# A change to a kernel

A Trainium2 kernel in raw Bass. Each change is traced through the code before it is run; then its result is given, and at the end why.

## The inputs

From the reference program:

~~~python
D_MODEL = 2048
BATCH = 1
SEQ = 256
DEPTH = 1
DILATED_GROUPS = ((128, 1), (512, 4), (2048, 16))
N_ATTN_GROUPS = len(DILATED_GROUPS)
HEADS_PER_GROUP = 4
HEAD_DIM = 128
N_ATTN_HEADS = N_ATTN_GROUPS * HEADS_PER_GROUP
QKV_W = N_ATTN_HEADS * HEAD_DIM
ATTN_OUT = HEADS_PER_GROUP * HEAD_DIM
REL_BUCKETS = 32
REL_MAX_DIST = 2048
D_INNER = 2 * D_MODEL
SSM_HEAD_DIM = 64
SSM_HEADS = D_INNER // SSM_HEAD_DIM
SSM_GROUPS = 8
HEADS_PER_SSM_GROUP = SSM_HEADS // SSM_GROUPS
D_STATE = 128
CONV_K = 4
CHUNK = 128
CONV_DIM = D_INNER + 2 * SSM_GROUPS * D_STATE
D_FF = ((8 * D_MODEL // 3 + 255) // 256) * 256
SPLITS = (QKV_W, QKV_W, QKV_W, D_INNER, CONV_DIM, SSM_HEADS, D_MODEL, D_MODEL)
N_IN = sum(SPLITS)
EPS = 1e-6
BRANCH_WIDTH = D_MODEL // 2
N_BRANCH = 3
PLE_DIM = 256
NORM_EPS = 1e-6
LRU_BLOCK = 64
LRU_BLOCKS = BRANCH_WIDTH // LRU_BLOCK
CONV_WIDTH = 4
LRU_C = 8.0
NSA_HEADS = BRANCH_WIDTH // HEAD_DIM
NSA_KV_HEADS = 2
CMP_BLOCK = 32
CMP_STRIDE = 16
def setup_inputs(seed=0):
    out = dict(first_inputs(seed))
    for name, value in second_inputs(seed + 1).items():
        if name != "x":
            out[name + "_2"] = value
    return out
def setup_inputs(seed=0):
    import zlib
    import numpy as np
    out = dict(_drawn_inputs(seed))
    spreads = {}
    factors = {'b_mod': 3.621,
     'conv_b': 8.0,
     'd_skip': 4.404,
     'ssm_norm_w': 3.161,
     'conv_b_2': 2.744,
     'lru_ba_2': 52.161,
     'lru_bx_2': 22.084,
     'cmp_pos_2': 8.0,
     'nsa_q_gain_2': 8.0,
     'nsa_k_gain_2': 8.0,
     'fox_q_gain_2': 8.0,
     'fox_k_gain_2': 8.0}
    for name, (base, spread) in spreads.items():
        noise = np.random.default_rng([zlib.crc32(name.encode()), seed]).standard_normal(out[name].shape)
        drawn = base * np.exp(spread * noise) if base else spread * noise
        out[name] = jnp.asarray(drawn.astype(out[name].dtype))
    for name, factor in factors.items():
        out[name] = (out[name] * factor).astype(out[name].dtype)
    return out
~~~

## The kernel

This version passes the check below. Parts that the changes do not touch are left out, as marked.

~~~python
from contextlib import ExitStack
import numpy as np
import concourse.bass as bass
from concourse import mybir
F32 = mybir.dt.float32
F32R = mybir.dt.float32r
ALU = mybir.AluOpType
ACT = mybir.ActivationFunctionType
AX = mybir.AxisListType
P = 128
S = 256
D = 2048
# ... lines 13 to 19 left out
PHASES = [
    ("qkv", 36, 36), ("dt", 1, 1), ("gs", 16, 16),
    ("ssm0", 40, 40), ("sp0", 16, 16), ("ssm1", 40, 40), ("sp1", 16, 16),
# ... lines 23 to 29 left out
C0, E0 = {}, {}
_c = _e = 0
for _n, _k, _r in PHASES:
    C0[_n], E0[_n] = _c, _e
# ... lines 34 to 56 left out
def first_and_second_block(nc, w16, w11, wm, cst_d, onehot, xt, pt, wab, cw2, out):
    ctx = ExitStack()
    with ctx:
        BASE = 16512
        CSTB = BASE + 98304
        W = CSTB + 9216
        def sb(name, shape, offset, dt=F32):
            return nc.alloc_sbuf_tensor_at(name, shape, dt, offset=offset)
# ... lines 65 to 81 left out
        sums = sb("sums", [P, 2, 4], CSTB + 7744)
        rsum = sb("rsum", [P, 2, 4], CSTB + 7776)
        cact = sb("cact", [P, 16], CSTB + 7808)
        aneg = sb("aneg", [P, 1], CSTB + 7872)
        nudge = sb("nudge", [P, 8], CSTB + 7904)
        spl = sb("spl", [P, 8], CSTB + 7936)
        rstd = sb("rstd", [P, S], CSTB + 8192)
        def C(name, a=0, n=1):
            return cst[:, CO[name] + a:CO[name] + a + n]
        def Cd(name, a):
            return cst[:, CO[name] + a:CO[name] + a + 1]
        ident = C("ident", 0, 128)
        xT = sb("xT", [P, DT, S], W)
        sqT = sb("sqT", [P, DT, S], W + 16384)
        mraw_a = sb("mraw_a", [P, 4, 4, 512], W + 36864)
        mraw_b = sb("mraw_b", [P, 4, 4, 512], W + 57344)
# ... lines 98 to 104 stand in the diff
        att_lo = sb("att_lo", [P, 4, S], W + 53248, F32R)
        dtr = sb("dtr", [64, S], W + 57344)
        dts = sb("dts", [64, 6, S], W + 58368)
        biasT = sb("biasT", [P, 2, 3, S], W + 75776)
        lgt = sb("lgt", [P, 2, 4, S], W + 81920)
        pT = sb("pT", [P, 2, 8, P], W + 90112)
        ovec = sb("ovec", [P, 2, P], W + 64512)
        gsb = sb("gsb", [P, 8, S], W + 65536)
        gsr = sb("gsr", [P, 8, S], W + 49152)
        brow = sb("brow", [4, 3, 512], W + 98304)
        oneh = sb("oneh", [33, 3, 512], W + 81920)
        y_hi = sb("y_hi", [P, 16, S], W, F32R)
        y_lo = sb("y_lo", [P, 16, S], W + 16384, F32R)
        accS = sb("accS", [P, DT, S], W + 32768)
        Z = W + 57344
        ub = sb("ub", [P, 2, 259], Z)
# ... lines 121 to 191 left out
        accp = ctx.enter_context(nc.psum_tensor("accp", [P, 2, 512], F32))
        pw = ctx.enter_context(nc.psum_tensor("pw", [P, 6, 512], F32))
# ... lines 194 to 197 left out
        bw_d = nc.dram_tensor("bw_d", [4, P, 3 * 512], F32, kind="Internal").ap()
# ... lines 199 to 207 left out
        mod_in = [sem(f"mod_in{j}") for j in range(4)]
        mod_used = sem("mod_used")
# ... lines 210 to 213 left out
        cz_ok = sem("cz_ok")
        macc_ok = sem("macc_ok")
# ... lines 216 to 251 left out
        for name, n in (("sp1", 16), ("ga", 16), ("wo", 16), ("fi", 88), ("fo", 16),
# ... lines 253 to 255 left out
        NMOD1 = 8
        YB = (3, 4, 0, 1)
        B2, _b = {}, 0
        for name, n in (("lx", 8), ("lg", 8), ("mga", 16), ("bf", 1), ("nq", 20), ("ng", 8), ("mgb", 16),
                        ("fx", 24), ("fg", 8), ("mgc", 16)):
            B2[name] = _b
            _b += n
        NSA_N = [0, 2, 4, 6, 12, 16]
        BATCH = [(kind, 4 * g, q) for g in range(2) for q in (1, 0) for kind in range(3)]
        BATCH += [(3, 4 * g, q) for g in range(2) for q in (1, 0)]
        NSA_B = 12
        RIDES = {b: [b + 1] for b in range(1, 7)} | {NSA_B + b: [2 * b, 2 * b + 1] for b in range(4)}
        CLOSED = [n for n, b in enumerate(BATCH) if b[0] >= 2]
        UNITS = [(j, q) for j in range(4) for q in (1, 0)]
        GS = [[3 + 2 * u, 4 + 2 * u] if u < 5 else [8 + u] for u in range(8)]
        MORDER = [0, 4, 1, 5, 2, 6, 3, 7] + list(range(8, 24))
        MSTAGES = [(0, 14, mraw_a, 4), (14, 17, mraw_b, 4), (17, 19, mraw_b, 4), (19, 20, mraw_b, 2), (20, 24, mraw_c, 2)]
        MACC = (macc, macp)
        MPIECE = {}
        for n0, c0, k, per in ((8, 4, 24, 1.25), (14, C0["sp0"] + 4, 12, 1), (17, C0["sp1"] + 4, 8, 1),
                               (19, C0["wo"] + 2, 4, 2), (20, C0["fi"] + 4, 16, 2)):
            for i in range(k):
                MPIECE.setdefault(c0 + int(i * per), []).append(4 * n0 + i)
# ... lines 279 to 286 stand in the diff
                    return buf[:, (m - 4 * a) % ring]
        block = ctx.enter_context(nc.Block())
        @block.sync
        def _(sp):
            sp.dma_start(cst[:, :], cst_d).then_inc(cst_in, 16)
            def piece(m):
                for a, b, _, ring in MSTAGES:
                    if 4 * a <= m < 4 * b and m >= 4:
                        sp.wait_ge(mod_used, max(4 * a, m - ring + 1))
                b = MORDER[m // 4]
                sp.dma_start(mod_slot(m), wm[one(b), m % 4].rearrange("a p k n -> p (a k) n")).then_inc(mod_in[m % 4], 16)
            def load(c):
                if c >= 4:
                    sp.wait_ge(used, 2 * (c - 4) + 2)
                if C0["fo"] <= c < C0["lx"]:
                    n = c - C0["fo"]
# ... lines 303 to 312 left out
            for c in range(1, CHUNKS):
# ... lines 314 to 316 left out
                for m in MPIECE.get(c, ()):
# ... lines 318 to 327 left out
        def _(pool):
            def lo_quarter(n, src):
                pool.wait_ge(quarter_hi, n + 1)
                t = slice(4 * (n % 4), 4 * (n % 4) + 4)
                nc.gpsimd.tensor_tensor(act_lo[:, t, :], src[:, t, :], act_hi[:, t, :].bitcast(F32), ALU.subtract).then_inc(quarter_lo, 1)
# ... lines 333 to 337 left out
        def _(pe):
            def chunk(c, e, rhs, nk=16, start=True, stop=True, n=S):
                if start and e >= 2:
                    pe.wait_ge(evac, e - 1)
                acc = accp[:, e % 2, 0:n]
                pe.wait_ge(lo_done, c + 1)
                for h in range(2):
                    for k in range(8 * h, min(nk, 8 * h + 8)):
# ... lines 346 to 349 left out
                        pe.matmul(acc, wh, xh, start=first, stop=False)
                        pe.matmul(acc, wh, xl, start=False, stop=False)
                        mm = pe.matmul(acc, wl, xh, start=False, stop=last)
                    mm.then_inc(used, 1)
            def acts(k):
                return act_hi[:, k, :], act_lo[:, k, :]
            def mod_block(n):
                pe.wait_ge(macc_ok, n + 1)
                if n:
                    pe.wait_ge(mod_ok, n)
                for j in range(4):
                    mm = pe.matmul(pw[:, 5, j:j + 1], MACC[n % 2][:, j * P:(j + 1) * P], ones[:, 0:1], start=True, stop=True)
                mm.then_inc(mod_mm, 1)
            def mod_rows(n):
                if n >= 2:
                    pe.wait_ge(macc_ok, n - 1)
# ... lines 366 to 374 stand in the diff
                        pe.wait_ge(quarter_lo, 4 * n + k // 4 + 1)
                    return acts(k)
                chunk(c, e, rhs)
            def rms(n, src):
                pe.wait_ge(rq, n)
                for k in range(DT):
                    mm = pe.matmul(pw[:, 4, 0:S], ones[:, :], src[:, k, :], start=k == 0, stop=k == DT - 1)
                mm.then_inc(rm, 1)
            def rms_summed(n, cols):
                pe.wait_ge(rq, n)
                pe.matmul(pw[:, 4, 0:cols], ones[:, :], ssum[:, :, :].rearrange("p a n -> p (a n)")[:, 0:cols],
                          start=True, stop=True).then_inc(rm, 1)
            pe.wait_ge(ones_ok, 1)
            pe.wait_ge(cz_ok, 1)
            for n in range(NMOD1):
                mod_rows(n)
                if n == 1:
                    rms(1, sqT)
                if n:
                    mod_block(n - 1)
            mod_block(NMOD1 - 1)
# ... lines 396 to 403 stand in the diff
                mm = pe.matmul(pw[0:4, g, :], C("rel", 4 * g, 4)[0:33, :], oneh[0:33, g, :], start=True, stop=True)
            mm.then_inc(brow_mm, 1)
            def gs_chunk(c):
                chunk(C0["gs"] + c, E0["gs"] + c, acts)
            gs_chunk(0)
            for n in range(6):
                if n >= 2:
                    pe.wait_ge(tp_ev, n - 1)
                for m in range(2):
                    for t in range(2):
                        mm = pe.transpose(pw[:, 4 + n % 2, (2 * m + t) * P:(2 * m + t + 1) * P],
                                          qkv[:, 24 + 2 * n + m, t * P:(t + 1) * P], ident)
                mm.then_inc(tp_mm, 1)
            def logits(u):
                j, q = UNITS[u]
                nk = P * (q + 1)
# ... lines 420 to 497 left out
                        pe.matmul(pw[:, 2, :], bnat[:, :], xdd[:, :], start=True, stop=True).then_inc(s0_mm, 1)
                pe.wait_ge(m_ok, g + 1)
                pe.wait_ge(ce_ok, g + 1)
                pe.wait_ge(s0_ev, g + 2)
                pe.wait_ge(y_ev, 4 * g + 1)
                for t in range(4):
                    for r in range(2):
                        hh = 2 * t + r
                        o = pw[64 * r:64 * r + 64, YB[t], 0:S]
                        hc = slice(hh * 64, hh * 64 + 64)
                        pe.matmul(o[:, 0:P], xdt[:, 0, hc], dec[:, hh, 0, :], start=True, stop=True)
                        pe.matmul(o[:, P:S], xdt[:, 1, hc], dec[:, hh, 1, :], start=True, stop=False)
                        mm = pe.matmul(o[:, P:S], st0[:, hc], acb[:, hh, 1, :], start=False, stop=True)
                    mm.then_inc(y_mm, 1)
                for t in range(4):
                    pe.wait_ge(sq_ok, 4 * g + t + 1)
                    pe.matmul(pw[:, 5, 0:S], ones[:, :], sq[:, :], start=t == 0, stop=t == 3).then_inc(ssq_mm, 1)
# ... lines 515 to 522 stand in the diff
                        pe.wait_ge(sm, n)
                    return rhs(k)
                return f
            def ys(k):
                return y_hi[:, k, :], y_lo[:, k, :]
            for h in range(2):
                for i in range(0, 2):
# ... lines 530 to 535 stand in the diff
                pe.wait_ge(lo_done, C0["ap"] + c + 1)
                for h in range(2):
                    e = E0["ap"] + 2 * c + h
                    pe.wait_ge(evac, e - 1)
                    for m in range(2):
                        for k in range(4):
                            kk, s2 = 8 * h + 4 * m + k, (C0["ap"] + c) % 4
                            acc = accp[:, e % 2, m * S:(m + 1) * S]
                            pe.matmul(acc, whi[:, s2, kk, :], att_hi[:, k, :], start=k == 0, stop=False)
                            pe.matmul(acc, whi[:, s2, kk, :], att_lo[:, k, :], start=False, stop=False)
                            mm = pe.matmul(acc, wlo[:, s2, kk, :], att_hi[:, k, :], start=False, stop=k == 3)
                    mm.then_inc(used, 1)
            eight("ga", acts)
            merged = lambda k: (mg_hi[:, k, :], mg_lo[:, k, :])
            pe.wait_ge(post, 4 + POST0["wo"])
            eight("wo", merged, late(merged, 15, acts_ok, 2))
            rms_summed(2, S)
# ... lines 553 to 560 stand in the diff
                        rhs = lambda k, q=q: (hid_hi[:, KFO * q + k, :], hid_lo[:, KFO * q + k, :])
                        if i == 0 and m == 0 and q == 3:
                            rhs = late(rhs, KFO - 1, acts_ok, 4)
                        chunk(C0["fo"] + 4 * m + q + 8 * i, E0["fo"] + m + 2 * i, rhs,
                              nk=KFO, start=q == 0, stop=q == 3)
            pe.wait_ge(post, 4 + POST0["fo"])
            down(0)
            for i in range(1, 8):
                down(i)
            rms_summed(3, 2 * S)
            def sixteen(ph, rhs=acts, first=None):
                def part(i):
                    for j in range(8):
                        chunk(C0[ph] + j + 8 * i, E0[ph] + j + 8 * i, first if first and i + j == 0 else rhs)
                part(0)
                for i in range(1, 2):
                    part(i)
            def halves(c, e, rhs, kts, ms=1):
                pe.wait_ge(lo_done, c + 1)
                for h in range(2):
                    n = 8 // kts // ms
                    for r in range(n):
                        eh = e + (h * n + r)
                        pe.wait_ge(evac, eh - 1)
                        for m in range(ms):
                            for k in range(kts):
                                kk = 8 * h + (r * ms + m) * kts + k
                                xh, xl = rhs(k)
                                acc = accp[:, eh % 2, m * S:(m + 1) * S]
                                pe.matmul(acc, whi[:, c % 4, kk, :], xh, start=k == 0, stop=False)
                                pe.matmul(acc, whi[:, c % 4, kk, :], xl, start=False, stop=False)
                                mm = pe.matmul(acc, wlo[:, c % 4, kk, :], xh, start=False, stop=k == kts - 1)
# ... lines 593 to 624 left out
            def head_sum(n, cols=512):
# ... lines 626 to 630 left out
                src = hq_[:, n % 2, :] if cols == 512 else kcs[:, 0, :]
                pe.matmul(pw[:, 5, 0:cols], ones[:, :], src, start=True, stop=True).then_inc(hm, 1)
            def transposes(srcs, n0):
                for n in range(len(srcs) // 2):
                    if n0 + n >= 2:
                        pe.wait_ge(tp_ev, n0 + n - 1)
                    for m in range(2):
                        for t in range(2):
                            mm = pe.transpose(pw[:, 2 + (n0 + n) % 2, (2 * m + t) * P:(2 * m + t + 1) * P],
# ... lines 640 to 651 left out
            for j in range(8):
                x, c, e = j // 4, C0["cmp"] + j, E0["cmp"] + j // 4
                acc = accp[0:30, e % 2, 0:256]
# ... lines 655 to 657 left out
                for h in range(2):
                    for k in range(4 * h, 4 * h + 4):
                        kk = 8 * (j % 4) + k
                        wh, wl = (w[:, c % 4, 2 * k:2 * k + 2, :].rearrange("p a n -> p (a n)") for w in (whi, wlo))
                        pe.matmul(acc, kp_hi[:, x, kk, :], wh, start=kk == 0, stop=False)
                        pe.matmul(acc, kp_lo[:, x, kk, :], wh, start=False, stop=False)
                        mm = pe.matmul(acc, kp_hi[:, x, kk, :], wl, start=False, stop=kk == 31)
# ... lines 665 to 699 left out
            def att_turn(b):
# ... lines 701 to 703 left out
                src = (lg3 if kind == 3 else lg2)[:, b % 2]
                for r in range(4):
                    for t in range(q + 1 if kind else 1):
                        rows, n = (P, P) if kind else (15, 15)
                        mm = pe.transpose(pw[0:rows, 2 + r // 2, (2 * (r % 2) + t) * P:(2 * (r % 2) + t + 1) * P],
                                          src[:, r, t * P:t * P + n], ident)
# ... lines 710 to 730 left out
            def attention(b0, b1, ph):
                att_logits(b0)
                for b in range(b0, b1):
                    if b + 1 < b1:
                        att_logits(b + 1)
                    rides = RIDES.get(b, [])
# ... lines 737 to 766 left out
                chunk(C0["pg"] + j, E0["pg"] + j, acts)
            for i in range(1, 4):
                for j in range(4):
                    chunk(C0["pg"] + j + 4 * i, E0["pg"] + j + 4 * i, acts)
        @block.scalar
        def _(act):
            def hi(c):
                if c >= CHUNKS:
                    return
                act.wait_ge(raw_in[c % 4], c // 4 * 16 + 16)
                if c >= 4:
                    act.wait_ge(used, 2 * (c - 4) + 2)
                k = KFO if C0["fo"] <= c < C0["lx"] else 16
                act.activation(whi[:, c % 4, 0:k, :], raw[:, c % 4, 0:k, :], ACT.Copy).then_inc(hi_done, 1)
            def split_hi(c):
                hi(c + 1)
# ... lines 783 to 788 stand in the diff
            def warm_root():
                act.activation(spl[:, 0:1], C("ident"), ACT.Sqrt)
            act.wait_ge(cst_in, 16)
            act.activation(cact[:, :], C("c", 0, 16), ACT.Silu).then_inc(cact_ok, 1)
            act.wait_ge(x_in, 16)
            act.activation(sqT[:, :, :], xT[:, :, :], ACT.Square).then_inc(rq, 1)
            for n in range(2):
                act.activation(nudge[:, n:n + 1], C("c", n, 1), ACT.Copy).then_inc(silu_d, 1)
            act.activation(nudge[:, 2:3], C("c"), ACT.Copy).then_inc(s0_ev, 1)
            root(1, rstd[:, :], sqT[:, 0, :])
            def hi_quarter(n, src):
                act.wait_ge(quarter, n + 1)
                t = slice(4 * (n % 4), 4 * (n % 4) + 4)
                act.activation(act_hi[:, t, :], src[:, t, :], ACT.Copy).then_inc(quarter_hi, 1)
            for n in range(NMOD1):
                act.wait_ge(mod_used, 4 * n + 4)
                if n >= 2:
                    act.wait_ge(mod_mm, n - 1)
                act.activation(MACC[n % 2][:, :], pw[:, n % 2, :], ACT.Copy).then_inc(macc_ok, 1)
                if n and n % 2 == 0:
                    hi_quarter(n // 2 - 1, xT)
            hi(0)
            hi_quarter(3, xT)
            split_hi(0)
# ... lines 813 to 818 stand in the diff
            take(36, 36, dtr[:, :], ACT.Identity, rows=64, bias=C("dtb")[0:64, :])
            act.wait_ge(spx, 1)
            act.activation(dts[:, 2, :], dts[:, 1, :], ACT.Exp, scale=-1.0).then_inc(spe, 1)
            act.activation(aneg[0:64, :], C("alog")[0:64, :], ACT.Exp).then_inc(spe, 1)
            act.wait_ge(brow_mm, 1)
            for g in range(3):
                ins = act.activation(brow[:, g, :], pw[0:4, g, :], ACT.Copy)
            ins.then_inc(brow_ev, 1)
            act.wait_ge(brow_ev, 1)
            act.dma_start(br_d, brow[:, :, :].rearrange("j g n -> j (g n)")).then_inc(brow_st, 16)
            def gs_take(c):
                if c % 4 == 0 and c >= 8:
                    act.wait_ge(gs_st, 16 * (c // 4 - 1))
                split_hi(C0["gs"] + c + 1)
                take(C0["gs"] + c, E0["gs"] + c, gsb[:, c % 8, :], ACT.Sigmoid)
                if c % 4 == 3:
# ... lines 835 to 844 left out
            for n in range(6):
                act.wait_ge(tp_mm, n + 1)
                act.activation(vnat[:, :, 2 * n:2 * n + 2, :].rearrange("p t m d -> p m t d"),
                               pw[:, 4 + n % 2, :].rearrange("p (m t d) -> p m t d", m=2, t=2),
                               ACT.Copy).then_inc(tp_ev, 1)
            def bias(u):
                j, q = UNITS[u]
                nk = P * (q + 1)
                src = bass.AP(tensor=bw_d.tensor, offset=bw_d.offset + j * P * 1536 + 255 - P * q,
                              ap=[[1535, P], [512, 3], [1, nk]])
                act.dma_start(biasT[:, u % 2, :, 0:nk], src).then_inc(bias_in[u % 2], 16)
# ... lines 856 to 859 left out
            for u in range(8):
# ... lines 861 to 874 left out
                act.activation(pT[:, u % 2, 0:6, :].rearrange("p (g t) n -> p g t n", t=2)[:, :, 0:q + 1, :],
                               flat[:, 0:768].rearrange("p (g t n) -> p g t n", g=3, t=2)[:, :, 0:q + 1, :],
                               ACT.Copy).then_inc(aC, 1)
# ... lines 878 to 882 left out
            def group(i, h, gg):
# ... lines 884 to 888 left out
                for j in range(10):
# ... lines 890 to 899 left out
                    if j == 9:
                        act.wait_ge(s0_mm, g + 1)
                        act.activation(st0[:, :], pw[:, 2, :], ACT.Copy).then_inc(s0_ev, 1)
# ... lines 903 to 916 left out
            def to_tm(ph, j, i, stride, base, c, e, buf, **kw):
                idx = POST0[ph] + base + stride * i
                act.wait_ge(post, idx + 1)
                take(c, e, buf[:, idx % 4, :], **kw)
            for h in range(2):
                if h:
                    act.wait_ge(mod_ok, 17)
                for i in range(0, 2):
                    group(i, h, 0)
                    group(i, h, 1)
                ph = f"sp{h}"
                for i in range(0, 4):
                    for j in range(4):
                        c, e = C0[ph] + j + 4 * i, E0[ph] + j + 4 * i
                        split_hi(c + 1)
                        if h == 0:
# ... lines 933 to 938 stand in the diff
                split_hi(C0["ap"] + c + 1)
                for h in range(2):
                    act.wait_ge(used, 2 * (C0["ap"] + c) + h + 1)
                    act.activation(accA[:, 4 * c + 2 * h:4 * c + 2 * h + 2, :],
                                   accp[:, (E0["ap"] + 2 * c + h) % 2, :].rearrange("p (m n) -> p m n", m=2),
                                   ACT.Copy).then_inc(evac, 1)
            def temps(ph, n, buf, func_of, last=False, first=0):
                def four(i):
                    for j in range(4):
# ... lines 948 to 953 stand in the diff
                    four(n - 1)
            act.wait_ge(used, 2 * C0["ga"])
            def gs_load(n):
                act.dma_start(gsr[:, n % 2 * 4:n % 2 * 4 + 4, :].rearrange("p k n -> p (k n)"),
                              gs_d[:, n * 4 * S:(n + 1) * 4 * S]).then_inc(gs_in[n % 2], 16)
            gs_load(0)
            gs_load(1)
            for i in range(4):
                if i in (1, 2):
                    act.wait_ge(post, 4 + POST0["ga"] + 4 * i)
                    gs_load(i + 1)
                temps("ga", i + 1, tm, lambda j: ACT.Sigmoid, first=i)
            act.wait_ge(acts_ok, 2)
            act.dma_start(x1[:, :, :], xt).then_inc(x_in, 16)
            temps("wo", 4, tm, lambda j: ACT.Copy)
            warm_root()
# ... lines 970 to 975 left out
            temps("fi", FF_T // 2, tf, lambda j: ACT.Copy if j % 2 else ACT.Silu)
# ... lines 977 to 1004 left out
            def branch(ph):
                for i in range(0, 2):
                    for j in range(4):
                        c = C0["wb" + ph] + j + 4 * i
                        split_hi(c + 1)
                        for h in range(2):
                            e = E0["wb" + ph] + 2 * j + h + 8 * i
                            act.wait_ge(used, 2 * c + h + 1)
                            act.activation(proj[:, one(i * 8 + (2 * j + h)), :], accp[:, e % 2:e % 2 + 1, 0:S], ACT.Copy).then_inc(evac, 1)
# ... lines 1014 to 1017 left out
            for i in range(2):
                for j in range(4):
# ... lines 1020 to 1031 left out
                    if j == 0:
# ... lines 1033 to 1035 left out
                        for t in range(4):
                            act.activation(lr[:, t, :], pw[:, t, 0:S], ACT.Sigmoid, bias=C("ba", 4 * i + t))
                            ins = act.activation(li[:, t, :], pw[:, t, S:2 * S], ACT.Sigmoid, bias=C("bx", 4 * i + t))
                        ins.then_inc(lru_g, 1)
# ... lines 1040 to 1049 left out
            def head_squares(n, src):
                if n >= 2:
                    act.wait_ge(hm, n - 1)
                act.activation(hq_[:, n % 2, :], src, ACT.Square).then_inc(hq, 1)
# ... lines 1054 to 1080 left out
            act.activation(hc[:, :, :, :].rearrange("p x m n -> p (x m n)"), pw[:, 4, 0:120], ACT.Copy).then_inc(hct_ev, 1)
            gate_of("ng", 0)
            def copy_out(n, dst):
                act.wait_ge(tp_mm, n + 1)
                act.activation(dst.rearrange("p t m d -> p m t d"),
                               pw[:, 2 + n % 2, :].rearrange("p (m t d) -> p m t d", m=2, t=2), ACT.Copy).then_inc(tp_ev, 1)
            act.wait_ge(kc_mm, 1)
            act.activation(kcT[:, :], pw[:, 0, 0:30], ACT.Copy)
            act.activation(kcs[:, 0, :], pw[:, 0, 0:30], ACT.Square).then_inc(hq, 1)
            act.activation(vcn[:, :, :].rearrange("p a n -> p (a n)"), pw[0:15, 1, 0:256], ACT.Copy).then_inc(kc_ev, 1)
# ... lines 1091 to 1094 left out
            def attention(b0, b1, ph):
                for b in range(b0, b1):
# ... lines 1097 to 1100 left out
                    for r in range(4):
                        kw = {"accum_out": sums[:, b % 2, r:r + 1]} if kind else {}
                        ins = act.activation(l[:, r, 0:n], l[:, r, 0:n], ACT.Exp, bias=nmx[:, b % 2, r:r + 1], **kw)
                    ins.then_inc(aX, 1)
                    for c in RIDES.get(b, []):
# ... lines 1106 to 1111 left out
                    act.activation(pt[0:rows, :, 0:k, :],
                                   pw[0:rows, 2:4, :].rearrange("p b (r t n) -> p (b r) t n", r=2, t=2)[:, :, 0:k, :],
                                   ACT.Copy).then_inc(aC, 1)
# ... lines 1115 to 1137 left out
            temps("w2", 4, tm2, lambda j: ACT.Copy)
            for c in range(2):
                split_hi(C0["ple"] + c + 1)
                for h in range(2):
                    act.wait_ge(used, 2 * (C0["ple"] + c) + h + 1)
                    for r in range(2):
                        e = E0["ple"] + 4 * c + 2 * h + r
                        m = 8 * c + 4 * h + 2 * r
                        act.activation(eT[:, m:m + 2, :], accp[:, e % 2, :].rearrange("p (m n) -> p m n", m=2), ACT.Copy).then_inc(evac, 1)
# ... lines 1147 to 1156 left out
        def _(dve):
# ... lines 1158 to 1166 left out
            def pair(hi, lo, src):
                dve.tensor_copy(hi, src)
                dve.drain()
                return dve.tensor_tensor(lo, src, hi.bitcast(F32), ALU.subtract)
            def rms_root(n, ss, v, width, r=None, sems=None):
                r = rstd[:, :] if r is None else r
                sm, sv, sr, tmp, rec = sems
                dve.wait_ge(sm[0], sm[1])
                dve.tensor_scalar(v, ss, 1.0 / width, EPS, ALU.mult, ALU.add)
                dve.drain()
                dve.reciprocal(rec, v).then_inc(sv, 1)
                dve.wait_ge(sr[0], sr[1])
                newton(r, v, tmp)
            def newton(r, v, tmp):
                dve.tensor_tensor(tmp, r, r, ALU.mult)
                dve.drain()
                dve.tensor_tensor(tmp, tmp, v, ALU.mult)
                dve.drain()
                dve.tensor_scalar(tmp, tmp, -0.5, 1.5, ALU.mult, ALU.add)
# ... lines 1186 to 1216 stand in the diff
                ax, e, s, s2 = t
                dve.scalar_tensor_tensor(ax, x, -1.0, x, ALU.mult, ALU.max).then_inc(x_ok or spx, 1)
                dve.wait_ge(spe, n)
                dve.tensor_scalar(s, e, 2.0, None, ALU.add)
                dve.drain()
                dve.reciprocal(s, s)
                dve.drain()
                dve.tensor_tensor(s, s, e, ALU.mult)
                dve.drain()
                dve.tensor_tensor(s2, s, s, ALU.mult)
                dve.drain()
                dve.tensor_scalar(e, s2, 1.0 / 15, None, ALU.mult)
                for d in (13, 11, 9, 7, 5, 3):
                    dve.drain()
                    dve.scalar_tensor_tensor(e, e, 1.0 / d, s2, ALU.add, ALU.mult)
                dve.drain()
                dve.scalar_tensor_tensor(e, e, 1.0, s, ALU.add, ALU.mult)
                dve.tensor_scalar(ax, x, 0.0, None, ALU.max)
                dve.drain()
# ... lines 1236 to 1249 stand in the diff
                dve.scalar_tensor_tensor(gain[:, t], modT[:, sc + 4 * m:sc + 4 * m + 4], 1.0, norm[:, t], ALU.add, ALU.mult)
                dve.drain()
                for k in range(4 * m, 4 * m + 4):
                    ins = dve.tensor_scalar(src[:, k, :], src[:, k, :], gain[:, k:k + 1], modT[:, sh + k:sh + k + 1],
                                            ALU.mult, ALU.add)
                ins.then_inc(quarter, 1)
            def low_quarter(n, src):
                dve.wait_ge(quarter_hi, n + 1)
                t = slice(4 * (n % 4), 4 * (n % 4) + 4)
                dve.tensor_tensor(act_lo[:, t, :], src[:, t, :], act_hi[:, t, :].bitcast(F32), ALU.subtract).then_inc(quarter_lo, 1)
            rms_root(1, pw[:, 4, 0:S], sqT[:, 1, :], D, sems=((rm, 1), rv, (rs, 1), sqT[:, 2, :], sqT[:, 0, :]))
            for m in range(4):
                dve.tensor_tensor(xT[:, 4 * m:4 * m + 4, :], xT[:, 4 * m:4 * m + 4, :],
                                  rstd[:, :].rearrange("p (a n) -> p a n", a=1).to_broadcast([P, 4, S]), ALU.mult)
            for n in range(NMOD1):
                mod_finish(n)
# ... lines 1266 to 1273 left out
            for c in range(36):
                split_lo(c + 1)
                ride(c)
# ... lines 1277 to 1285 left out
            for t in range(2):
                dve.tensor_tensor_scan(dts[:, 1, t * P:(t + 1) * P], dts[:, 4, 0:P], dts[:, 3, t * P:(t + 1) * P],
                                       0.0, ALU.mult, ALU.add)
            dve.drain()
            dve.tensor_scalar(dts[:, 2, 0:P], dts[:, 1, 0:P], dts[:, 1, P - 1:P], -1.0, ALU.subtract, ALU.mult).then_inc(ac_ok, 1)
            def biased(u):
# ... lines 1292 to 1301 left out
                dve.scalar_tensor_tensor(l, flat, ATT_SCALE, biasT[:, u % 2, :, 0:nk], ALU.mult, ALU.add)
# ... lines 1303 to 1338 left out
            def group(i, h, gg):
# ... lines 1340 to 1343 left out
                def convolve(j):
# ... lines 1345 to 1348 left out
                    dve.tensor_scalar(o, u[:, 0:S], Cd("cw", tile * 4), Cd("cb", tile), ALU.mult, ALU.add)
                    for k in range(1, 4):
                        dve.drain()
                        ins = dve.scalar_tensor_tensor(o, u[:, k:k + S], Cd("cw", tile * 4 + k), o, ALU.mult, ALU.add)
                    ins.then_inc(conv_d, 1)
# ... lines 1354 to 1358 left out
                for j in range(10):
# ... lines 1360 to 1362 left out
                    if j == 2:
                        dve.wait_ge(acb_in, 16 * g + 16)
                        for r in range(8):
                            for t in range(2):
                                ins = dve.tensor_scalar(dec[:, r, t, :], acb[:, r, t, :],
                                                        acn[:, t, one(gv * 8 + r)],
                                                        0.0, ALU.subtract, ALU.min)
                        ins.then_inc(dec_in, 1)
# ... lines 1371 to 1395 left out
                for t in range(4):
                    dve.wait_ge(y_mm, 4 * g + t + 1)
                    dve.scalar_tensor_tensor(x[:, t, :], x[:, t, :], Cd("dsk", 4 * g + t),
                                             pw[:, YB[t], 0:S], ALU.mult, ALU.add)
# ... lines 1400 to 1411 left out
            def posts8(ph, f):
                for j in range(16):
                    split_lo(C0[ph] + j + 1)
                    ride(C0[ph] + j)
                    if f is not None:
                        dve.wait_ge(evac, E0[ph] + j + 1)
                        f(j // 4, j % 4, (POST0[ph] + j) % 4)
            def posts(ph, n, f, last=False, first=0):
                def four(i):
                    for j in range(4):
                        split_lo(C0[ph] + j + 1 + 4 * i)
                        ride(C0[ph] + j + 4 * i)
                        dve.wait_ge(evac, (E0[ph] + j + 4 * i) + 1)
                        f(i, j, (POST0[ph] + j + 4 * i) % 4)
                if last:
                    four(0)
                for i in range(first or int(last), n - last):
                    four(i)
                if last:
                    four(n - 1)
            for h in range(2):
# ... lines 1433 to 1438 stand in the diff
                posts8(f"sp{h}", add_s if h else None)
                if h == 0:
                    for n in range(2):
                        dve.memset(ub[:, n, 0:3], 0.0)
                    dve.drain()
            dve.drain()
            dve.tensor_scalar(lcon[:, 0, :], C("lam", 0, 8), -1.0, None, ALU.mult)
            dve.drain()
            softplus(lcon[:, 0, :], [lcon[:, k, :] for k in (1, 2, 3, 4)], lcon[:, 5, :], 3, lam_x)
            dve.tensor_scalar(lcon[:, 5, :], lcon[:, 5, :], 8.0, None, ALU.mult)
            for c in range(4):
                split_lo(C0["ap"] + c + 1)
            def gate_a(i, j, s):
                m = one(i * 4 + j)
                if j % 4 == 0:
                    dve.wait_ge(gs_in[i % 2], i // 2 * 16 + 16)
# ... lines 1455 to 1457 left out
                dve.tensor_tensor(t2[:, j % 2, :].rearrange("p (a n) -> p a n", a=1), t2[:, j % 2, :].rearrange("p (a n) -> p a n", a=1), accS[:, m, :], ALU.add)
# ... lines 1459 to 1463 left out
            def add_x(i, j, s):
                m = one(i * 4 + j)
                dve.scalar_tensor_tensor(x1[:, m, :], tm[:, s:s + 1, :], modT[:, one(i * 4 + (32 + j))], x1[:, m, :],
                                         ALU.mult, ALU.add).then_inc(post, 1)
# ... lines 1468 to 1470 left out
                dve.tensor_tensor(ssum[:, 0:1, :], ssum[:, 0:1, :], sq1[:, 14:15, :], ALU.add)
# ... lines 1472 to 1497 left out
            for i in range(0, 8):
                for m in range(2):
# ... lines 1500 to 1504 left out
                    dve.scalar_tensor_tensor(x1r[:, k, :], tf[:, (POST0["fo"] + m) % 2:(POST0["fo"] + m) % 2 + 1, :],
                                             modT[:, one(i * 2 + (80 + m))], x1r[:, k, :], ALU.mult, ALU.add).then_inc(post, 1)
# ... lines 1507 to 1510 left out
                    dve.tensor_tensor(ssum[:, 0:1, :], ssum[:, 0:1, :], sqt, ALU.add)
                    dve.tensor_scalar(sqt, sqt, fin, None, ALU.mult)
                    dve.drain()
                    dve.scalar_tensor_tensor(ssum[:, 1:2, :], sqt, fin, ssum[:, 1:2, :], ALU.mult, ALU.add)
# ... lines 1515 to 1517 left out
            dve.tensor_scalar(v3, pw[:, 4, 0:S], 1.0 / D, EPS, ALU.mult, ALU.add)
# ... lines 1519 to 1523 left out
            dve.scalar_tensor_tensor(w, v3, EPS, w, ALU.mult, ALU.add)
# ... lines 1525 to 1535 left out
            for m in range(4):
                for k in range(4 * m, 4 * m + 4):
                    ins = dve.scalar_tensor_tensor(accM[:, k, :], x1r[:, k, :], lcon[:, k // 8, k % 8:k % 8 + 1], both, ALU.mult, ALU.mult)
# ... lines 1539 to 1543 left out
            for n in range(2):
                ins = dve.memset(ub2[:, n, 0:3], 0.0)
            dve.drain().then_inc(pad_ok, 1)
            def conv2(i, j, s):
                t = i * 4 + j
                u, o = ub2[:, j % 2:j % 2 + 1, :], uc[:, one(t), :]
                dve.tensor_scalar(o, u[:, :, 0:S], Cd("cw2", t * 4), Cd("cb2", t), ALU.mult, ALU.add)
                for k in range(1, 4):
                    dve.drain()
                    ins = dve.scalar_tensor_tensor(o, u[:, :, k:k + S], Cd("cw2", t * 4 + k), o, ALU.mult, ALU.add)
                ins.then_inc(post, 1)
            posts("lx", 2, conv2)
            dve.drain().then_inc(uc_ok, 1)
            for i in range(2):
# ... lines 1558 to 1564 left out
                dve.tensor_scalar(lw[:, :, :], lt[:, :, :], 1.0, None, ALU.add)
# ... lines 1566 to 1575 left out
                for t in range(4):
                    dve.tensor_tensor_scan(lt[:, t, :], la[:, t, :], lw[:, t, :], 0.0, ALU.mult, ALU.add)
                split_lo(C0["lg"] + 4 * i + 4)
                dve.drain()
                for t in range(4):
# ... lines 1581 to 1583 left out
                    ins = pair(yb_hi[:, 4 * i + t, :], yb_lo[:, 4 * i + t, :], gl[:, t, :])
                ins.then_inc(lru_y, 1)
# ... lines 1586 to 1590 left out
            def branch(ph):
                quiet("wb" + ph, 2)
                def merge(i, j, s):
# ... lines 1594 to 1596 left out
                    if ph != "a":
                        dve.drain()
                        dve.tensor_tensor(o if ph == "c" else accM[:, m, :], o, accM[:, m, :], ALU.add)
# ... lines 1600 to 1614 left out
            dve.tensor_tensor_scan(zf[f, :], sft[f, 0, :], sft[f, 4, :], 0.0, ALU.mult, ALU.add)
# ... lines 1616 to 1624 left out
            def head_norm(n, tiles, gain):
                rms_root(None, pw[:, 5, 0:512], hv_[:, :], P, hr_[:, :],
                         sems=((hm, n + 1), hv, (hr, n + 1), ht_[:, :], he_[:, :]))
                ins = dve.scalar_tensor_tensor(tiles, tiles, gain, hr_[:, :], ALU.mult, ALU.mult)
                dve.drain().then_inc(hn_ok, 1)
            def block_tokens():
                for x in range(2):
                    for v in range(2):
                        src = nk[:, 8 + 2 * x + v, :].rearrange("p (c t) -> p t c", t=16)
                        for r in range(2):
                            dve.tensor_tensor(kp[:, x, 16 * r:16 * r + 16, 15 * v:15 * v + 15], src[:, :, r:r + 15],
                                              C("pos", 32 * x + 16 * r, 16).rearrange("p (t a) -> p t a", a=1).to_broadcast([P, 16, 15]),
                                              ALU.add)
# ... lines 1638 to 1661 left out
            def att_bias(b):
# ... lines 1663 to 1670 left out
                if kind == 3:
                    for r in range(4):
                        dve.scalar_tensor_tensor(l[:, r, :], flat[:, r, :], cn[:, q, h0 + r:h0 + r + 1], mask, ALU.add, ALU.add)
                else:
                    dve.tensor_tensor(l, flat, mask.rearrange("p (a n) -> p a n", a=1).to_broadcast([P, 4, n]), ALU.add)
# ... lines 1676 to 1679 left out
            def att_scale(b):
# ... lines 1681 to 1685 left out
                if kind == 0:
                    dve.tensor_tensor(l, l, C("cmask", 30 + 15 * q, 15).rearrange("p (a n) -> p a n", a=1).to_broadcast([P, 4, 15]), ALU.mult)
                    dve.drain()
                    dve.tensor_reduce(s_, l, AX.X, ALU.add)
# ... lines 1690 to 1697 left out
                for r in range(4):
                    ins = dve.tensor_scalar(l[:, r, :], l[:, r, :], r_[:, r:r + 1], None, ALU.mult)
                ins.then_inc(aB, 1)
# ... lines 1701 to 1707 left out
            def gated(ph, src, g):
# ... lines 1709 to 1711 left out
                dve.tensor_tensor(src[:, t, :], src[:, t, :], gate[:, t, :], ALU.mult)
                dve.drain()
                pair(yb_hi[:, t, :], yb_lo[:, t, :], src[:, t, :]).then_inc(yb_ok, 1)
            def attention(b0, b1, ph, src):
                att_bias(b0)
                for b in range(b0, b1):
# ... lines 1718 to 1720 left out
                    rides = RIDES.get(b, [])
# ... lines 1722 to 1727 left out
                    if b == (b0 + b1) // 2 + 1:
                        gated(ph, src, 0)
                att_moved(b1 - 1)
                gated(ph, src, 1)
# ... lines 1732 to 1742 left out
            def add_x2(i, j, s):
                m = one(i * 4 + j)
                dve.tensor_tensor(x2T[:, m, :], x2T[:, m, :], tm2[:, s:s + 1, :], ALU.add).then_inc(post, 1)
# ... lines 1746 to 1753 left out
            def finish(i, j, s):
# ... lines 1755 to 1762 left out
                dve.tensor_tensor(x2T[:, m, :], x2T[:, m, :], o, ALU.add)
# ... lines 1764 to 1789 left out
def pack(a):
# ... lines 1791 to 1860 left out
    for name, src in (("gnq", "nsa_q_gain_2"), ("gnk", "nsa_k_gain_2"), ("gfq", "fox_q_gain_2"), ("gfk", "fox_k_gain_2")):
        put(name, f(src)[0][:, None])
# ... lines 1863 to 1880 left out
def kernel(**inputs):
# ... lines 1882 to 1885 left out
    arrays = {k: _np.ascontiguousarray(v) for k, v in pack(inputs).items()}
# ... lines 1887 to 1893 left out
~~~

## The check

Each version is built for the chip and then run in the instruction-level simulator with its race detector on. The run must end, and the outputs must be finite and agree with the reference within bounds. A version can fail by a data race, a semaphore race, a deadlock, NaN or inf, wrong values, a read of memory that it has not written, or a refusal by the build. The simulator fills memory that was never written with NaN and refuses most reads of bytes that still belong to an earlier tile.

## Change 1, to the kernel above

~~~diff
--- before.py
+++ after.py
@@ -98,7 +98,7 @@
         mraw_c = sb("mraw_c", [P, 2, 4, 512], W + 73728)
         macc = sb("macc", [P, 512], W + 98304)
         macp = sb("macp", [P, 512], W + 100352)
-        cz = sb("cz", [P, 16, 64], W + 69632)
+        cz = sb("cz", [P, 16, 32], W + 102400)
         qkv = sb("qkv", [P, 36, S], W)
         vnat = sb("vnat", [P, 2, 12, P], W + 36864)
         att_hi = sb("att_hi", [P, 4, S], W + 49152, F32R)
@@ -279,8 +279,9 @@
         MWAIT = {C0["sp0"] + 3: (grp, 5), C0["sp1"] + 3: (grp, 9), C0["fi"] + 3: (used, 2 * C0["fi"])}
         MDVE = {c - 2: ms for c, ms in MPIECE.items()}
         MLAST = {m // 4: c for c, ms in MDVE.items() for m in ms if m % 4 == 3}
-        MSUM = {c + 1: n for n, c in MLAST.items()}
-        MDONE = {c + 2: n for n, c in MLAST.items()}
+        MROW = {c + 1: n for n, c in MLAST.items()}
+        MSUM = {c + 2: n for n, c in MLAST.items()}
+        MDONE = {c + 3: n for n, c in MLAST.items()}
         def mod_slot(m):
             for a, b, buf, ring in MSTAGES:
                 if 4 * a <= m < 4 * b:
@@ -366,9 +367,22 @@
                 for j in range(4):
                     pe.wait_ge(mod_in[j], 16 * n + 16)
                     for k in range(4):
-                        mm = pe.matmul(pw[64 * (k % 2):64 * (k % 2) + 64, n % 2, :], cz[:, 4 * j + k, :], mod_slot(4 * n + j)[:, k, :],
-                                       start=j == 0 and k < 2, stop=j == 3 and k >= 2)
+                        mm = pe.matmul(pw[32 * k:32 * k + 32, n % 2, :], cz[:, 4 * j + k, :], mod_slot(4 * n + j)[:, k, :],
+                                       start=j == 0, stop=j == 3)
                     mm.then_inc(mod_used, 1)
+            def mod_piece(m):
+                n, j = m // 4, m % 4
+                pe.wait_ge(mod_in[j], 16 * n + 16)
+                if j == 0:
+                    pe.wait_ge(macc_ok, n)
+                for k in range(4):
+                    mm = pe.matmul(pw[32 * k:32 * k + 32, 4, :], cz[:, 4 * j + k, :], mod_slot(m)[:, k, :], start=j == 0, stop=j == 3)
+                mm.then_inc(mod_used, 1)
+            def ride(c):
+                for m in MDVE.get(c - 1, ()):
+                    mod_piece(m)
+                if c in MSUM:
+                    mod_block(MSUM[c])
             def first_chunk(c, e, n):
                 def rhs(k):
                     if k % 4 == 0:
@@ -396,8 +410,7 @@
             first_chunk(0, 0, 0)
             for c in range(1, 37):
                 chunk(c, c, acts)
-                if c in MSUM:
-                    mod_block(MSUM[c])
+                ride(c)
             pe.wait_ge(oneh_in, 16)
             pe.wait_ge(mod_ok, 14)
             for g in range(3):
@@ -515,8 +528,7 @@
             def eight(ph, rhs, first=None):
                 for j in range(16):
                     chunk(C0[ph] + j, E0[ph] + j, first if first and j == 0 else rhs)
-                    if C0[ph] + j in MSUM:
-                        mod_block(MSUM[C0[ph] + j])
+                    ride(C0[ph] + j)
             def late(rhs, k0, sm, n):
                 def f(k):
                     if k == k0:
@@ -530,6 +542,7 @@
                     group(i, h, 0)
                     group(i, h, 1)
                 pe.wait_ge(grp, 4 * h + 4)
+                pe.wait_ge(cz_ok, 2 + h)
                 eight(f"sp{h}", ys, late(ys, 12, grp, 4 * h + 5))
                 pe.wait_ge(mod_ok, 17 + 2 * h)
             for c in range(4):
@@ -553,8 +566,7 @@
             first_chunk(C0["fi"], E0["fi"], 1)
             for c in range(C0["fi"] + 1, C0["fo"]):
                 chunk(c, E0["fi"] + c - C0["fi"], acts)
-                if c in MSUM:
-                    mod_block(MSUM[c])
+                ride(c)
             def down(i):
                 for m in range(2):
                     for q in range(4):
@@ -783,6 +795,11 @@
             def take(c, e, out, func=ACT.Copy, n=S, rows=P, **kw):
                 act.wait_ge(used, 2 * c + 2)
                 act.activation(out, accp[0:rows, e % 2, 0:n], func, **kw).then_inc(evac, 1)
+            def ride(c):
+                if c in MROW:
+                    n = MROW[c]
+                    act.wait_ge(mod_used, 4 * n + 4)
+                    act.activation(MACC[n % 2][:, :], pw[:, 4, :], ACT.Copy).then_inc(macc_ok, 1)
             def root(n, o, v):
                 act.wait_ge(rv, n)
                 act.activation(o, v, ACT.Sqrt).then_inc(rs, 1)
@@ -813,6 +830,7 @@
             for c in range(36):
                 split_hi(c + 1)
                 take(c, c, qkv[:, one(c), :])
+                ride(c)
             act.wait_ge(mod_ok, 14)
             act.dma_start(oneh[:, :, :], onehot).then_inc(oneh_in, 16)
             split_hi(37)
@@ -933,6 +951,7 @@
                             take(c, e, accS[:, one(i * 4 + j), :])
                         else:
                             to_tm(ph, j, i, 4, j, c, e, tm)
+                        ride(c)
             act.wait_ge(lam_x, 1)
             act.activation(lcon[:, 2, :], lcon[:, 1, :], ACT.Exp, scale=-1.0).then_inc(spe, 1)
             for c in range(4):
@@ -948,6 +967,7 @@
                         c, e = C0[ph] + j + 4 * i, E0[ph] + j + 4 * i
                         split_hi(c + 1)
                         to_tm(ph, j, i, 4, j, c, e, buf, func=func_of(j))
+                        ride(c)
                 for i in range(first, n - last):
                     four(i)
                 if last:
@@ -1186,31 +1206,11 @@
                 dve.drain()
                 dve.tensor_tensor(r, r, tmp, ALU.mult)
                 dve.drain()
-            def mod_piece(m):
-                n, j = m // 4, m % 4
-                acc = MACC[n % 2]
-                src = mod_slot(m)
-                dve.wait_ge(mod_in[j], 16 * n + 16)
-                for k in range(4):
-                    a = 4 * j + k
-                    if a == 0:
-                        ins = dve.tensor_scalar(acc[:, :], src[:, 0, :], cact[:, 0:1], None, ALU.mult)
-                    else:
-                        ins = dve.scalar_tensor_tensor(acc[:, :], src[:, k, :], cact[:, a:a + 1], acc[:, :], ALU.mult, ALU.add)
-                    if k < 3:
-                        dve.drain()
-                ins.then_inc(mod_used, 1)
-                if j < 3:
-                    dve.drain()
-                else:
-                    dve.drain().then_inc(macc_ok, 1)
             def mod_finish(n):
                 dve.wait_ge(mod_mm, n + 1)
                 b = MORDER[n]
                 dve.tensor_tensor(modT[:, 4 * b:4 * b + 4], pw[:, 5, 0:4], C("bmod", 4 * b, 4), ALU.add).then_inc(mod_ok, 1)
             def ride(c):
-                for m in MDVE.get(c, ()):
-                    mod_piece(m)
                 if c in MDONE:
                     mod_finish(MDONE[c])
             def softplus(x, t, o, n, x_ok=None):
@@ -1236,14 +1236,16 @@
                 dve.scalar_tensor_tensor(o, e, 2.0, ax, ALU.mult, ALU.add)
                 dve.drain()
             dve.memset(ones[:, :], 1.0).then_inc(ones_ok, 1)
-            dve.memset(cz[:, :, :], 0.0)
-            dve.drain()
             for s_, n in ((post, 4), (cb_ev, 1), (xt_ev, 2), (y_ev, 1), (grp, 1)):
                 for _ in range(n):
                     dve.memset(nudge[:, 4:5], 0.0).then_inc(s_, 1)
                     dve.drain()
             dve.wait_ge(cact_ok, 1)
-            dve.tensor_copy(cz[:, :, 0:1], cact[:, :].rearrange("p (k a) -> p k a", a=1)).then_inc(cz_ok, 1)
+            def spread():
+                dve.memset(cz[:, :, :], 0.0)
+                dve.drain()
+                dve.tensor_copy(cz[:, :, 0:1], cact[:, :].rearrange("p (k a) -> p k a", a=1)).then_inc(cz_ok, 1)
+            spread()
             def modulate(m, src, gain, norm, sh, sc):
                 t = slice(4 * m, 4 * m + 4)
                 dve.drain()
@@ -1433,6 +1435,7 @@
                 for i in range(0, 2):
                     group(i, h, 0)
                     group(i, h, 1)
+                spread()
                 def add_s(i, j, s):
                     m = one(i * 4 + j)
                     dve.tensor_tensor(accS[:, m, :], accS[:, m, :], tm[:, s:s + 1, :], ALU.add).then_inc(post, 1)
~~~

### Trace

Step 1, inventory in diff order.
- `cz` shrinks to [P,16,32] and moves to W+102400.
- `MROW`/`MSUM`/`MDONE` become last piece key +1/+2/+3 (they were `MSUM` +1, `MDONE` +2).
- `mod_rows` uses four 32-row column tiles in banks 0/1. A new PE `mod_piece` targets bank 4 and increments `mod_used`. PE `ride` issues pieces for key c-1, then `mod_block`.
- The PE qkv loop, `eight` and the fi loop call `ride`. PE waits `cz_ok` 2+h before each sp phase.
- ACT gets `ride`: bank 4 to `MACC`, incrementing `macc_ok`. It is called in qkv, sp and `temps`.
- DVE `mod_piece` is removed and DVE `ride` keeps only `mod_finish`. `spread()` rebuilds `cz` at the start and after each h's groups.

Step 2, space and overlap. W = 16512+98304+9216 = 124032. `cz` takes 16*32*4 = 2048 bytes, ending at W+104448 = 228480, below 224 KiB = 229376. `macp` ends at W+102400, so they only touch. `brow` is 6144 bytes from W+98304 and also ends at W+104448, so it covers `cz` on rows 0-3. Is `cz` still needed when `brow` is written? PE waits `mod_ok` 14 before the brow matmuls, so block 13's pieces are finished. `spread()` rewrites `cz` before sp0, and PE waits `cz_ok` 2. Group buffers above W+98304, if any, are in left-out lines.

Step 3, matmul shape. `cz[:, 4j+k, :]` is 128x32 with column 0 holding silu(c) and zeros elsewhere. The output goes to partitions 32k..32k+31, starts 0/32/64/96, which are the column tile starts the Trainium skill gives in its TensorE page. `start=j == 0` is issued once per quadrant. The skill's PSUM page clears written-bits per bank and quadrant, so the four k groups do not erase one another. All 128 rows are written, 124 of them with zeros. `mod_block` then contracts 128 rows with `ones`, giving the full sum over 16 k-tiles. The value is right, and the old uninitialised-row question does not arise.

Step 4, bank 4. At qkv the keys are 2+int(1.25i): 2,3,4,5,7,... and PE runs piece 32 in `ride(3)`. DVE's read of `pw[:, 4, 0:S]` in `rms_root(1)` precedes the quarters that `first_chunk` waits for through `quarter_lo`, so that read is done. Block n's first piece waits `macc_ok` n, the ACT read of block n-1. The transposes into bank 4 come after `mod_ok` 14, which implies `macc_ok` 14. At wo, `mod_block(19)` waits `macc_ok` 20 before `rms_summed(2, S)` writes bank 4. These orders hold.

Step 5, `MACC` reuse. ACT `ride` has no `mod_mm` wait. Could it overwrite `MACC[n % 2]` while `mod_block(n-2)` reads? It waits `mod_used` 4n+4. PE issues block n's last piece after `mod_block(n-1)`, and the TensorE page states that matmuls complete in program order. That count therefore covers the older read.

Step 6, removed DVE work and the ring. Does the DVE `memset(ub[:, n, 0:3])` after sp0 hit `mraw_b`? `ub` starts at W+57344, inside slot 0 (8192 bytes), whose last sp0 piece is m=64, read by PE in `ride(sp0+11)`. The last `split_lo` there, called with sp0+16, is for chunk sp0+17, whose `hi` waits `used` through chunk sp0+13. The body of `split_lo` is left out, but a wait on its `hi` puts the memset after that read. In sp0 a load of m that reuses a slot of the ring waits for piece m-4, consumed at least four chunks back, so no cycle forms there.

Step 7, middle trip in qkv, block 8. Keys are 2,3,4,5 and `MLAST[8]`=5. PE runs the last piece in `ride(6)`; ACT at c=6 waits `mod_used` 36 and copies; PE at 7 runs the next first piece (if keyed) and `mod_block(8)` on `macc_ok` 9; DVE at c=8 finishes. DVE has already done `split_lo(9)`, so PE is not starved. For block 13 the last key is 2+28 = 30, giving row 31, sum 32, done 33, all below 36.

Step 8, sp0. Pieces 56..67 are keyed by `C0["sp0"] + 4 + i` in `MPIECE`, i=0..11, so up to sp0+15. `MDVE` subtracts 2: sp0+2..sp0+13. `MLAST`: block 14 at sp0+5, block 15 at sp0+9, block 16 at sp0+13. For block 16, `MROW` is sp0+14, `MSUM` is sp0+15 and `MDONE` is sp0+16. The phase has 16 chunks (`("sp0", 16, 16)`), so PE and ACT reach their entries at j=14 and 15. DVE's `posts8` runs `for j in range(16)` with `ride(C0[ph] + j)`, ending at sp0+15. The old `MDONE` was exactly sp0+15.

Step 9, who else could call `mod_finish(16)`? sp0+16 equals `C0["ssm1"]`. In the printed code DVE calls `ride` only in the qkv loop, `posts8` and `posts`. The ssm chunks run through DVE `group`, whose head is partly left out. No piece, sum or finish key fell in an ssm phase before, and the diff adds no `ride` there on any engine. On the printed lines, `mod_finish(16)` is never emitted.

Step 10, consequence. After sp0, PE executes `pe.wait_ge(mod_ok, 17 + 2 * h)` with h=0, needing 17. Blocks 0..15 give only 16. ACT at h=1 also executes `act.wait_ge(mod_ok, 17)`. DVE goes on into group h=1 and needs their results. The next `mod_finish`, for block 17, lies in sp1, beyond those groups, so nothing raises `mod_ok` to 17.

Step 11, the other phases. sp1: last piece i=7 at sp1+11, key 9, done at sp1+12, inside. wo: `MLAST` wo+6, done wo+9, inside. fi: last key fi+32, done fi+35, inside 88. Only block 16 slips out.

Step 12, weighing. The tiles, flags and buffer orders traced here hold. The lost `mod_finish(16)` is certain on every schedule unless a left-out line of DVE `group` calls `ride`. The forecast is that PE and ACT stall on `mod_ok` 17 after sp0, a hang met before any output exists.

Verdict before the run: it deadlocks (chance of passing: 8 in 100).

### Result

The version deadlocked.

~~~text
DeadlockException: Deadlock detected!
simulate(): machine quiescent with 14 timeline(s) still parked — deadlock:
  Core 0: ACT waits for DVE, DVE waits for ACT.
  Core 0: ACT is stuck at I-30207 (EventSemaphore, just before kernel.py:905): mod_ok (Sem124) is 16 and must be >= 17. DVE I-34723 (TensorTensor, kernel.py:1212) would add 1, but comes 488 instructions after I-34098, where DVE is stuck; 6 more instructions would add to it.
  Core 0: DVE is stuck at I-34098 (TensorTensor, kernel.py:1183): hi_done (Sem104) is 111 and must be >= 112. ACT I-30211 (Activation, kern
~~~

## Trying a fix

Steps 8 to 10 name this fault: `mod_finish(16)` has key sp0+16, and `posts8` ends at sp0+15. Hence `mod_ok` stays at 16 where ACT needs 17. DVE wants `hi_done` 112, chunk 111 in ssm1, from that ACT; the message is cut there.

~~~diff
--- before.py
+++ after.py
@@ -1419,4 +1419,5 @@
                         dve.wait_ge(evac, E0[ph] + j + 1)
                         f(j // 4, j % 4, (POST0[ph] + j) % 4)
+                ride(C0[ph] + 16)
             def posts(ph, n, f, last=False, first=0):
                 def four(i):
~~~

After the last sp0 trip, DVE waits for `mod_mm` 17 and raises `mod_ok` to 17. PE reaches `mod_block(16)` in `ride(C0["sp0"] + 15)` with every low part already made, so no cycle forms. For sp1 the added key is absent from `MDONE`. The remaining risk is later: `cz` is not rebuilt before wo and fi, and left-out buffers may cover W+102400 by then. Chance of passing: 66 in 100.

The patched version passed the check.

The run confirms that the one call after the `posts8` loop supplies the missing `mod_finish(16)`; the patched version was not run on a chip. It cures the fault and keeps PE column tiles and the one-chunk lag. In sp1 the call finds no key. Setting `MDONE` back to `c + 2` is another place, untested, at the cost of that lag. The `cz` risk in left-out buffers raised no error in this run.

## Why change 1 failed

The rule is that of a Python loop that builds the program: a key in `MDONE` emits `mod_finish` only if some DVE `ride` is called with that key. It comes from the code, and the message agrees. Before the change block 16 had the last key that `posts8` visits, so it was protected with no trip to spare. A chip would hang too (not run): the increment is missing from the program, and the cross-wait needs no simulator rule.

The trace in hindsight. Steps 8 to 10 decided it, and they hold. Step 9 rested on the partly left-out DVE `group`; the message settles that doubt: with `mod_ok` at 16 it counts seven increments still to come (one plus six more), which are those of blocks 17 to 23, so block 16 has none. Step 6 rested on the left-out body of `split_lo`, and step 2 on unprinted group buffers. The deadlock does not settle those, but the patched version keeps the same buffers and passes. Step 11, which found the other phases inside their loops, fits a repair that adds one call and acts only after sp0.

To carry over. When a pipeline keyed by loop index gains a stage, recompute the last key of each phase and compare it with the final index at which the handler is called. A key past the end of a Python loop, if no other call of the handler has that key, silently drops its instruction and any increment it carries.
